# A change to a kernel

A Trainium2 kernel in raw Bass. Each change is traced through the code before it is run; then its result is given, and at the end why.

## The inputs

From the reference program:

~~~python
D_MODEL = 2048
BATCH = 1
SEQ = 512
DEPTH = 1
HEAD_DIM = 64
D_RWKV = 1024
D_FOX = D_MODEL - D_RWKV
H_RWKV = D_RWKV // HEAD_DIM
H_FOX = D_FOX // HEAD_DIM
D_DECAY_LORA = 64
D_AAA_LORA = 64
D_GATE_LORA = 160
D_FF = 4 * D_MODEL
D_PLE = 256
Q_BLOCK = 128
NORM_EPS = 1e-6
GN_EPS = 64e-5
N_SHIFT = 3 * D_RWKV + D_DECAY_LORA + D_AAA_LORA + D_GATE_LORA
D_IN = N_SHIFT + 3 * D_FOX + H_FOX
RWKV_SPLITS = [D_RWKV, 2 * D_RWKV, 3 * D_RWKV, 3 * D_RWKV + D_DECAY_LORA, 3 * D_RWKV + D_DECAY_LORA + D_AAA_LORA]
FOX_SPLITS = [D_FOX, 2 * D_FOX, 3 * D_FOX]
kernel_name = "hybrid_rwkv7_fox_parallel_heads"
_drawn_inputs = setup_inputs
def setup_inputs(seed: int = 0) -> dict:
    key = jax.random.key(seed)
    ks = jax.random.split(key, 32)
    f32 = jnp.float32
    def nrm(k, shape, scale):
        return jax.random.normal(k, shape, f32) * scale
    L = DEPTH
    return {
        "x": nrm(ks[0], (BATCH, SEQ, D_MODEL), 1.0),
        "p": nrm(ks[1], (DEPTH, BATCH, SEQ, D_PLE), 1.0),
        "norm_mix": 1.0 + nrm(ks[2], (L, D_MODEL), 0.02),
        "w_in": nrm(ks[3], (L, D_MODEL, D_IN), D_MODEL ** -0.5),
        "mu_shift": 0.5 + nrm(ks[4], (L, N_SHIFT), 0.1),
        "w0": nrm(ks[5], (L, D_RWKV), 0.5),
        "w2": nrm(ks[6], (L, D_DECAY_LORA, D_RWKV), D_DECAY_LORA ** -0.5),
        "a0": nrm(ks[7], (L, D_RWKV), 0.1),
        "a2": nrm(ks[8], (L, D_AAA_LORA, D_RWKV), D_AAA_LORA ** -0.5),
        "g2": nrm(ks[9], (L, D_GATE_LORA, D_RWKV), D_GATE_LORA ** -0.5),
        "k_k": 0.85 + nrm(ks[10], (L, D_RWKV), 0.02),
        "k_a": 1.0 + nrm(ks[11], (L, D_RWKV), 0.02),
        "r_k": nrm(ks[12], (L, H_RWKV, HEAD_DIM), 0.1),
        "gn_w": 1.0 + nrm(ks[13], (L, D_RWKV), 0.02),
        "gn_b": nrm(ks[14], (L, D_RWKV), 0.02),
        "b_f": 3.0 + nrm(ks[15], (L, H_FOX), 1.0),
        "q_norm": 1.0 + nrm(ks[16], (L, HEAD_DIM), 0.02),
        "k_norm": 1.0 + nrm(ks[17], (L, HEAD_DIM), 0.02),
        "w_out": nrm(ks[18], (L, D_MODEL, D_MODEL), D_MODEL ** -0.5),
        "norm_mlp": 1.0 + nrm(ks[19], (L, D_MODEL), 0.02),
        "w_ff1": nrm(ks[20], (L, D_MODEL, D_FF), D_MODEL ** -0.5),
        "w_ff2": nrm(ks[21], (L, D_FF, D_MODEL), D_FF ** -0.5),
        "norm_ple": 1.0 + nrm(ks[22], (L, D_MODEL), 0.02),
        "w_ple_gate": nrm(ks[23], (L, D_MODEL, D_MODEL), D_MODEL ** -0.5),
        "w_ple_proj": nrm(ks[24], (L, D_PLE, D_MODEL), D_PLE ** -0.5),
        "norm_final": 1.0 + nrm(ks[25], (D_MODEL,), 0.02),
    }
def setup_inputs(seed=0):
    import zlib
    import numpy as np
    out = dict(_drawn_inputs(seed))
    spreads = {}
    factors = {'norm_mix': 3.358,
     'a0': 2.994,
     'k_k': 200.0,
     'k_a': 5.58,
     'gn_w': 58.112,
     'gn_b': 62.768,
     'q_norm': 32.492,
     'k_norm': 37.654,
     'norm_mlp': 11.604,
     'norm_ple': 200.0,
     'norm_final': 20.369,
     'p': 8.0,
     'w_ple_gate': 8.0,
     'w_ple_proj': 8.0}
    for name, (base, spread) in spreads.items():
        noise = np.random.default_rng([zlib.crc32(name.encode()), seed]).standard_normal(out[name].shape)
        drawn = base * np.exp(spread * noise) if base else spread * noise
        out[name] = __import__('jax').numpy.asarray(drawn.astype(out[name].dtype))
    for name, factor in factors.items():
        out[name] = (out[name] * factor).astype(out[name].dtype)
    return out
~~~

## The kernel

This version passes the check below. Parts that the changes do not touch are left out, as marked.

~~~python
import numpy as np
from contextlib import ExitStack
import concourse.bass as bass
from concourse import mybir
F32 = mybir.dt.float32
F32R = mybir.dt.float32r
ALU = mybir.AluOpType
ACT = mybir.ActivationFunctionType
AX = mybir.AxisListType
P = 128
D = 2048
T = 512
KT = D // P
# ... lines 14 to 22 left out
EPS = 1e-6
GN_EPS = 64e-5
UK = KT // 2
NEG = -1e30
# ... lines 27 to 39 stand in the diff
Z_LEAD = 3
DECAY = float(np.exp(-0.5))
C_ID, C_ONE, C_MASK, C_LVT, C_LVL = 0, 128, 256, 384, 448
C_BLK, C_HEAD, C_CAUS = 832, 960, 974
# ... lines 44 to 78 left out
def build(nc, x, p, norm_mix, w_in, mu_shift, w0, w2, a0, a2, g2, k_k, k_a, r_k, gn_w, gn_b, b_f, q_norm,
# ... lines 80 to 82 left out
    def sg(name):
        name = AGAIN[name][0] if name in AGAIN else name
        if name not in sems:
            sems[name] = ctx.enter_context(nc.semaphore(name))
        return sems[name]
    def past(name):
        return AGAIN[name][1]
# ... lines 90 to 109 left out
    rstd = sb("rstd", [P, T], top)
    row_at = [top[0]]
    sumsq = sb("sumsq", [P, T], top)
    sq = sb("sq", [P, 2, T], top)
# ... lines 114 to 124 left out
    acc_pair = nc.alloc_psum_tensor("acc", [P, 2, T], F32)
    acc = [acc_pair[:, i, :] for i in range(2)]
# ... lines 127 to 142 left out
    grown_v = grown_d.rearrange("k p t -> p k t")
    h_v = h_d.rearrange("k p t -> p k t")
    rows = [("norm_mix", norm_mix, 16), ("norm_mlp", norm_mlp, 16), ("norm_ple", norm_ple, 16),
# ... lines 146 to 159 left out
    w_in_v, w_out_v, ff1_v, ff2_v, gate_v = (w_view(w) for w in (w_in, w_out, w_ff1, w_ff2, w_ple_gate))
# ... lines 161 to 286 left out
    HT = T // 2
    UNITS = 7
    PAIRS = FF // (2 * P)
    RING = 3 * PAIRS // 4
    STEPS = PAIRS + RING
# ... lines 292 to 296 left out
    grown_part = sb("grown_part", [P, 2, T], [sums_at])
# ... lines 298 to 303 left out
    mix = sb("mix", [P, UNITS, NJ, T], at, F32R)
# ... lines 305 to 307 left out
    h2 = sb("h2", [P, KT, T], [base])
    stream = sb("hidden", [P, KT, 2, T], [base + 32 * 1024], F32R)
    g_hi_all = sb("g_hi_all", [P, KT, T], [base + 96 * 1024], F32R)
    g_lo_all = sb("g_lo_all", [P, KT, T], [base + 128 * 1024], F32R)
    hidden_sums = sb("hidden_sums", [P, 4, HT], [base + 162 * 1024])
    rows_y = sb("rows_y", [P, KT, T], [base + 128 * 1024])
    row_pair_of = (sumsq, tmp)
    g_hi, g_lo = ([t[:, k, :] for k in range(KT)] for t in (g_hi_all, g_lo_all))
# ... lines 316 to 322 left out
    A11, A12, S1, S2, S3, S4, A22 = range(UNITS)
# ... lines 324 to 338 left out
    Z_ODD = 2
    M_OUT = Z_TILES
    M_FF = M_OUT + KT
    M_FF2 = M_FF + STEPS * UNITS // 2
    M_GATE = M_FF2 + KT
# ... lines 344 to 350 stand in the diff
        if slot == NJ:
            return mix_last[:, u0:u0 + n, c]
        if i is None:
            return mix[:, u0:u0 + n, slot, c]
        return mix[:, u0:u0 + n, bass.ds(i + slot, 1), c].rearrange("p u a t -> p (u a) t")
    def ring_parts(u, c):
        return mix[:, u, :, c], mix_last[:, u, c]
    raw_turned = [0]
    free_after = (0, 1, 1, 3, 3, 3, 3, 4)
    turn_banks = [bank[2], bank[4], bank[5], acc[0], bank[0], acc[1], bank[1]]
# ... lines 361 to 364 left out
    last_prob_banks = [prob_banks[0][0:2] + [acc[0][:, 0:2 * P], bank[3][:, 0:P]],
                       [bank[0][:, :], bank[1][:, P:], bank[2][:, 0:2 * P], bank[1][:, 0:P]]]
    prts = [prt, pr[:, 0, :, :]]
    with nc.Block() as block:
        @block.sync
        def _(sp):
            raw_turned[0] = 0
            def unit(slot, src, n):
                sp.wait_ge(sg("w_split"), n + 1)
                sp.dma_start(w_raw[:, slot ^ raw_turned[0], :, :], src).then_inc(sg(f"w_landed{slot}"), 16)
            def stream(view, row, column, m, tiles, outer=0):
                with sp.Fori(0, tiles // 2) as i:
                    for b in range(2):
                        for s in range(2):
                            unit(s, view[:, row + s * UK:row + (s + 1) * UK, bass.ds(i * (2 * P) + (column + b * P), P)],
                                 i * 4 + outer + Z_ODD + 2 * m + 2 * b + s)
# ... lines 381 to 384 left out
            sp.dma_start(*row_pair(*rows[0])).then_inc(sg("first_landed"), 16)
            others = [row_pair(*row) for row in rows[1:]]
# ... lines 387 to 407 left out
            def pair_units(i, m, t):
                for s in range(2):
                    sp.wait_ge(sg("w_split"), i * (2 * Z_PAIR) + (Z_ODD + 2 * m + s + 1))
                    sp.sem_inc(sg("waits_taken"), 1)
                    sp.dma_start(w_raw[:, s, :, :], w_in_v[:, s * UK:(s + 1) * UK, bass.ds(i * P + (Z_COLUMNS[t] + (m - 2) // Z_PAIR * P), P)]).then_inc(
                        sg(f"w_landed{s}"), 16)
            def load_pair(i):
                sp.wait_ge(sg("side_inputs_used"), i + 1)
                sp.sem_inc(sg("waits_taken"), 1)
                sp.dma_start(wa_in[0:64, :], w2[0, :, bass.ds(i * P, P)]).then_inc(sg("side_landed"), 16)
                sp.dma_start(wa_in[64:128, :], a2[0, :, bass.ds(i * P, P)]).then_inc(sg("side_landed"), 16)
                sp.wait_ge(sg("c_stored"), 16)
                for k in range(2):
                    sp.dma_start(ncb[:, k, :], c_d[bass.ds(i * 2 + k, 1), :].broadcast_to([P, T])).then_inc(sg("side_landed"), 16)
# ... lines 422 to 425 left out
            sp.wait_ge(sg("operand_split"), KT)
            sp.wait_ge(sg("h_stored"), 64)
            for dst, src in ((xin_wa[:, 1:], z_d[0]), (xin_g[:, 1:], z_d[1]), *((xin_h[r, 1:], zo_d[0:32, :]) for r in quarters),
# ... lines 429 to 431 left out
                sp.dma_start(dst, src).then_inc(sg("once_landed"), 16)
# ... lines 433 to 497 left out
            def store_grown(i, j):
                sp.wait_ge(sg("h_ready"), i * 2 + (KT + 2 * j + 2))
# ... lines 500 to 502 left out
                sp.dma_start(h_v[:, bass.ds(2 * i + 2 * j, 2), :], h[:, bass.ds(2 * i + 2 * j, 2), :]).then_inc(sg("h_stored_again"), 16)
# ... lines 504 to 509 left out
            def load_parts(p, i=0):
                waits = ((0, 3, 1), (2, 3, 5), (1, 4, 5))
                for which, sums_made, turn in waits:
                    if p:
                        sp.wait_ge(sg("weight_sums_made"), i * 4 + (past("weight_sums_made") + 4 * (p - 1) + sums_made))
                        sp.sem_inc(sg("waits_taken"), 1)
                        sp.wait_ge(sg("w_split"), i * UNITS + (FIRST + UNITS * (p - 1) + turn + 3))
                        sp.sem_inc(sg("waits_taken"), 1)
                    if which == 0:
                        sp.dma_start(parts[:, 0, :, :], ff1_parts[:, 0, :, bass.ds(i * (2 * P) + 2 * P * p, 2 * P)]).then_inc(sg("part_landed0"), 16)
                    else:
                        sp.dma_start(parts[:, 1, :, (which - 1) * P:which * P],
                                     ff1_parts[:, 1, :, bass.ds(i * (2 * P) + (2 * P * p + (which - 1) * P), P)]).then_inc(sg(f"part_landed{which}"), 16)
            sp.wait_ge(sg("h_stored_again"), past("h_stored_again") + 16 * 5)
            sp.wait_ge(sg("squares_ready"), KT + 10)
# ... lines 525 to 530 left out
            def load_second_parts(t, which):
                p, m = PAIRS + t, t % UK
                sums_made, turn = ((3, 1), (4, 5), (3, 5))[which]
                sp.wait_ge(sg("weight_sums_made"), past("weight_sums_made") + 4 * (p - 1) + sums_made)
                sp.wait_ge(sg("w_split"), FIRST + UNITS * (p - 1) + turn + 3)
                for to, k0, n in ((m, t, UK - m), (0, (t + UK - m) % RING, m)) if m else ((0, t, UK // 2), (UK // 2, t + UK // 2, UK // 2)):
# ... lines 537 to 541 left out
            def hidden_block(u, k):
                if u in (A11, A12):
                    return hid_d[k, :, u, 0:HT].rearrange("a p t -> p a t")
                if u == A22:
                    return hid_d[k, :, 1, HT:T].rearrange("a p t -> p a t")
                return hid_sums_d[k, :, u - S1, :].rearrange("a p t -> p a t")
            def fill(n):
                u = FILL_TURN[n]
                sp.wait_ge(sg("unit_done"), FIRST + 2 + UNITS * (PAIRS - 1) + n + 1)
                if n >= 4:
                    sp.wait_ge(sg(f"refill_landed{n % 4}"), past(f"refill_landed{n % 4}") + 32)
                sp.dma_start(ring_parts(u, slice(HT, T))[0].bitcast(F32), hidden_block(u, slice(0, NJ))).then_inc(sg(f"refill_landed{n % 4}"), 16)
                sp.dma_start(mix_last[:, u:u + 1, HT:T].bitcast(F32), hidden_block(u, slice(NJ, UK))).then_inc(sg(f"refill_landed{n % 4}"), 16)
            def refill(t, b):
                u, n = BATCHES[b]
                k = (t + UK) % RING
                if t == 0:
                    sp.wait_ge(sg(f"refill_landed{b}"), past(f"refill_landed{b}") + FILLED[b])
                sp.wait_ge(sg("unit_done"), FIRST + 2 + UNITS * (PAIRS + t) + (2, 4, 6, 7)[b])
                src = (hid_d[k, :, :, 0:HT], hid_sums_d[k, :, 0:2, :], hid_sums_d[k, :, 2:4, :], hid_d[k, :, 1:2, HT:T])[b]
                sp.dma_start(ring(u, n, t % UK, slice(HT, T)).bitcast(F32), src).then_inc(sg(f"refill_landed{b}"), 16)
            def moved(t):
                return past("rows_moved") + 32 * t + 32 * max(t - UK, 0)
            def load_rows(t):
                sp.wait_ge(sg("rows_moved"), moved(t))
                for b in range(2):
                    sp.dma_start(row_pair_of[b][:, :], grown_d[2 * (t % UK) + b]).then_inc(sg("rows_moved"), 16)
            def store_rows(t):
                sp.wait_ge(sg("rows_grown"), past("rows_grown") + 2 * (t + 1))
                sp.wait_ge(sg("rows_moved"), moved(t) + (32 if t >= UK else 0))
                for b in range(2):
                    sp.dma_start(grown_d[2 * (t % UK) + b], row_pair_of[b][:, :]).then_inc(sg("rows_moved"), 16)
# ... lines 574 to 589 stand in the diff
                if t < RING - 1:
                    if t == 0:
                        sp.wait_ge(sg("hidden_stored"), past("hidden_stored") + 16 * RING)
                        sp.wait_ge(sg("sums_stored"), past("sums_stored") + 16 * RING)
# ... lines 594 to 601 left out
                if t < RING - 1:
                    refill(t, 1)
                if t >= UK:
                    load_rows(t)
                if t < RING - 1:
                    refill(t, 2)
                    refill(t, 3)
            def load_staged(q):
                if q < 4:
                    sp.wait_ge(sg("weight_sums_made"), past("weight_sums_made") + 4 * STEPS)
                    sp.wait_ge(sg("w_split"), FIRST + UNITS * (STEPS - 1) + 3 + 3)
                    sp.wait_ge(sg("hidden_stored"), past("hidden_stored") + 16 * PAIRS)
                    sp.wait_ge(sg("sums_stored"), past("sums_stored") + 16 * RING)
# ... lines 615 to 635 stand in the diff
            gate_units(0)
            sp.wait_ge(sg("unit_done"), 2 + Z_ODD + 2 * M_GATE)
            sp.dma_start(p_in[:, :, :], p.rearrange("l a (b q) n -> q (l a b) n", q=P)).then_inc(sg("p_landed"), 16)
            def ple_weights(b, c0, n):
                sp.wait_ge(sg("ple_split"), n + 1)
                sp.dma_start(pw[:, b, :, :], ple_v[:, :, bass.ds(c0, P)]).then_inc(sg(f"ple_landed{b}"), 16)
# ... lines 642 to 654 left out
        def _(pe):
            pe.sem_inc(sg("unit_done"), 2 + Z_ODD)
# ... lines 657 to 659 left out
            def gemm(dst, hi, lo, n, width=P, ready=None, beside=None, by_pair=None):
                for s in range(2):
                    pe.wait_ge(sg("w_split"), n + s + 3)
                    for k in range(UK):
                        kt = s * UK + k
                        if ready is not None and k == 0:
                            pe.wait_ge(sg("operand_split"), ready + (UK if s == 0 else KT))
                        wh, wl = w_hi[:, s, k, 0:width], w_lo[:, s, k, 0:width]
                        if by_pair is not None and kt % 2 == 0:
                            pe.wait_ge(sg("operand_split"), by_pair + kt + 2)
                        mm(dst, wh, hi[kt], start=kt == 0, stop=False)
                        mm(dst, wh, lo[kt], start=False, stop=False)
                        last = mm(dst, wl, hi[kt], start=False, stop=kt == KT - 1)
                        if k == UK - 1:
                            last.then_inc(sg("unit_done"), 1)
                        if beside and k % (UK // 2) == UK // 2 - 1:
                            beside(s + (k + 1) / UK)
            def tiles(m, count, hi, lo, ready=None, outer=0, after=None, beside=None):
                with pe.Fori(0, count // 2) as i:
                    for b in range(2):
                        pe.wait_ge(sg("acc_taken"), i * 2 + outer + (m + b + 1))
# ... lines 681 to 683 left out
            def spread_sumsq(n):
                pe.wait_ge(sg("squares_summed"), 2 + KT * (n + 1))
                mm(bank[1 if n == 1 else 3][:, :], ones, sumsq[:, :], start=True, stop=True).then_inc(sg("sumsq_spread"), 1)
            pe.wait_ge(sg("first_landed"), 32)
            mm(bank[0][:, 0:16], prow[0:16, 0, :], ident[0:16, 0:16], start=True, stop=True).then_inc(sg("gain_transposed"), 1)
            def sum_squares(g):
                pe.wait_ge(sg("squares_ready"), NB * g + NB)
# ... lines 691 to 693 left out
            def narrow(k):
                if k == 0:
                    pe.wait_ge(sg("narrow_split"), 1)
                pe.wait_ge(sg("operand_split"), k + 1)
# ... lines 698 to 819 left out
            def grown(dst, lhs, rhs, a, b, lv):
                for j in range(H):
                    for q in range(2):
                        for g in range(2):
                            i, o = heads[q ^ (g & a)], heads[q ^ (g & b)]
                            last = mm(low(dst[g])[o, j, :], lhs(i, g * H + j), rhs(i, g * H + j),
                                      start=lv == 1 and j == 0, stop=lv > 1 or j == H - 1, skip_group_check=lv > 1)
                return last
# ... lines 828 to 987 left out
            def half_tile(b, k0, u, beside=None, ready=None):
                pe.wait_ge(sg("w_split"), u + 3)
                for k in range(UK):
# ... lines 991 to 996 left out
                    if k == UK - 1:
                        last.then_inc(sg("unit_done"), 1)
# ... lines 999 to 1043 left out
            for m in range(KT):
                if m > 1:
                    pe.wait_ge(sg("half_taken"), m - 1)
                half_tile(m % 2, UK, Z_ODD + 2 * M_OUT + m, beside_half(m), None if m else fox_ready)
            pe.wait_ge(sg("operand_split"), 2 * KT)
            with pe.Fori(0, KT // 2) as i:
                for b in range(2):
                    pe.wait_ge(sg("half_taken"), KT - 1 + b)
                    pe.wait_ge(sg("acc_taken"), i * 2 + (M_OUT + b + 1))
                    half_tile(b, 0, i * 2 + (Z_ODD + 2 * M_OUT + KT + b))
# ... lines 1054 to 1057 left out
            def seven_products(i, p):
                for u, (_, x, dst, fresh) in enumerate(pair_order(p)):
                    wh, wl = slots[slot_of[u]]
                    pe.wait_ge(sg("w_split"), i * UNITS + (FIRST + UNITS * p + max(turn_of(p, v) for v in range(u + 1)) + 3))
                    if p == 0:
                        if u in (3, 4, 5):
                            pe.wait_ge(sg("products_taken"), past("products_taken") + (1, 3, 4)[u - 3])
                    elif u == 6:
                        pe.wait_ge(sg("hidden_summed"), i + (past("hidden_summed") + p))
# ... lines 1067 to 1078 stand in the diff
                        if p == 0 and u == 0 and j == 0:
                            pe.wait_ge(sg("mix_split"), past("mix_split") + 4 * (NJ - 1) + 1)
                        if p == 0 and j == NJ:
                            pe.wait_ge(sg("mix_split"), past("mix_split") + 4 * NJ + (-1, 2, 3, 4, 4, 4, 5)[u])
                        mm(dst[:, :], wh[:, j, :], mixed(x, j, p < PAIRS), start=fresh and j == 0, stop=False, skip_group_check=True)
                        last = mm(dst[:, 0:HT], wl[:, j, :], mixed(x, j, p < PAIRS)[:, 0:HT], start=False, stop=j == NJ, skip_group_check=True)
                    last.then_inc(sg("unit_done"), 1)
# ... lines 1086 to 1091 left out
            with pe.Fori(0, RING - 1) as i:
                seven_products(i, PAIRS + 1)
            streams = ([stream[:, k, 0, :] for k in range(KT)], [stream[:, k, 1, :] for k in range(KT)])
            pe.wait_ge(sg("acc_taken"), M_FF2 + 1)
            gemm(acc[0][:, :], *streams, Z_ODD + 2 * M_FF2, by_pair=2 * KT)
            pe.wait_ge(sg("acc_taken"), M_FF2 + 2)
            gemm(acc[1][:, :], *streams, Z_ODD + 2 * M_FF2 + 2)
            tiles(M_FF2 + 2, KT - 2, *streams)
# ... lines 1100 to 1118 left out
            def turn_tokens(u):
                cb, q = u // 4, u % 4
                pe.wait_ge(sg("final_ready"), 4 * cb + 4)
                if u == 3:
                    pe.wait_ge(sg("acc_taken"), 1 + M_GATE + KT)
                if u == 4:
                    pe.wait_ge(sg("ple_taken"), 1 + KT)
                if u == 5:
                    pe.wait_ge(sg("acc_taken"), 2 + M_GATE + KT)
# ... lines 1128 to 1140 left out
            pe.wait_ge(sg("squares_summed"), 1 + KT * 4)
            sum_tokens(sumsq, True)
            pe.wait_ge(sg("squares_ready"), 4 * KT)
            sum_tokens(sq[:, 1, :], False).then_inc(sg("sumsq_spread"), 1)
# ... lines 1145 to 1147 left out
        def _(act):
# ... lines 1149 to 1154 left out
            act.sem_inc(sg("w_hi_ready"), Z_ODD)
# ... lines 1156 to 1168 left out
            def fold(hi, gain, f, n, b, gains=True):
                act.wait_ge(sg("h_ready"), n + 1)
                if gains:
                    A(hi[:, bass.ds(f, 1), :], h2[:, bass.ds(f, 1), :], ACT.Copy, scale=pc(gain, f)).then_inc(sg("operand_hi_ready"), 1)
                act.wait_ge(sg("squares_summed"), n + 1)
                settled()
                A(sq[:, b:b + 1, :], h2[:, bass.ds(f, 1), :], ACT.Square).then_inc(sg("squares_ready"), 1)
# ... lines 1176 to 1200 left out
            def stage(m, count, outer=0, body=None, between=None):
                with act.Fori(0, count // 2) as i:
                    for b in range(2):
                        next_units(i, m + b, outer, None if b else between)
                        if body:
                            body(i, b)
# ... lines 1207 to 1554 left out
            def fill_hi(n):
# ... lines 1556 to 1559 left out
                last.then_inc(sg("refill_hi_ready"), 1)
            def refill_hi(i, t, b):
# ... lines 1562 to 1564 left out
                A(ring(u, n, t % UK, slice(0, HT), turn), ring(u, n, t % UK, slice(HT, T), turn).bitcast(F32), ACT.Copy).then_inc(sg("refill_hi_ready"), 1)
            def second_his(i, t):
# ... lines 1567 to 1575 left out
                for u in range(5, UNITS):
                    product_hi(i, p, u)
                if t < RING - 1:
# ... lines 1579 to 1595 left out
            for g in range(RING // UK):
                if g:
                    second_his(0, g * UK)
                with act.Fori(0, UK - 2) as i:
                    second_his(i, g * UK + 1)
                second_his(0, g * UK + NJ)
            def first_hidden(q):
# ... lines 1603 to 1613 stand in the diff
            raw_turned[0] = 1
            stage(M_GATE - KT, KT, body=lambda i, b: fold(g_hi_all, "norm_ple", 2 * i + b, 2 * i + (b + 2 * KT), b))
            def prepare():
                root(2)
# ... lines 1618 to 1622 left out
            def gated(i, b):
                act.wait_ge(sg("gate_scaled"), 2 * i + (b + 1))
                A(gt[:, b, :], ev[:, b, :], ACT.Sigmoid).then_inc(sg("gate_ready"), 1)
                fold(None, None, 2 * i + b, 2 * i + (b + 3 * KT), b, gains=False)
                f = bass.ds(2 * i + b, 1)
                A(h2[:, f, :], h2[:, f, :], ACT.Copy, scale=pc("norm_final", 2 * i + b)).then_inc(sg("final_ready"), 1)
# ... lines 1629 to 1656 left out
        def _(dve):
# ... lines 1658 to 1674 left out
            def lo_unit(s, n, width=P):
                dve.wait_ge(sg("w_hi_ready"), n + 1)
                V.tensor_tensor(w_lo[:, s, :, 0:width], w_raw[:, s ^ raw_turned[0], :, 0:width], w_hi[:, s, :, 0:width].bitcast(F32),
                                ALU.subtract).then_inc(sg("w_split"), 1)
# ... lines 1679 to 1685 left out
            def fold(hi, lo, gain, f, n):
                dve.wait_ge(sg("operand_hi_ready"), n + 1)
                V.scalar_tensor_tensor(lo[:, bass.ds(f, 1), :], h2[:, bass.ds(f, 1), :], pc(gain, f), hi[:, bass.ds(f, 1), :].bitcast(F32),
                                       ALU.mult, ALU.subtract).then_inc(sg("operand_split"), 1)
            def mean_square(n, sums=bank[3], rows=1):
                dve.wait_ge(sg("sumsq_spread"), n + 1)
                V.tensor_scalar((rstd if n == 1 else tmp)[:, :], sums[:, :], 1.0 / (rows * D), EPS, ALU.mult, ALU.add).then_inc(sg("mean_square_ready"), 1)
# ... lines 1693 to 1698 left out
            def stage(m, count, outer=0, body=None, early=None, between=None):
                with dve.Fori(0, count // 2) as i:
                    for b in range(2):
                        if b:
                            next_units(i, m + b, outer)
                        else:
                            next_units(i, m, outer, early, between)
                        dve.wait_ge(sg("unit_done"), i * 4 + outer * 2 + (2 + Z_ODD + 2 * (m + b + 1)))
                        body(i, b)
            def take_x(f, b):
                dve.wait_ge(sg("x_transposed"), f + 5)
                V.tensor_copy(h[:, bass.ds(f, 1), :], bank[1 + b][:, :].rearrange("p (a t) -> p a t", a=1)).then_inc(sg("h_ready"), 1)
# ... lines 1711 to 1734 left out
                V.tensor_tensor(ev[:, b, :], acc[b][:, :], rstd[:, :], ALU.mult).then_inc(sg("acc_taken"), 1)
# ... lines 1736 to 1744 left out
                            V.tensor_tensor(ev[:, b, :], acc[b][:, :], rstd[:, :], ALU.mult).then_inc(sg("acc_taken"), 1)
# ... lines 1746 to 1762 left out
                    V.tensor_scalar(f3[:, :], f1[:, :], -1.0, None, ALU.mult).then_inc(sg("c_ready"), 1)
# ... lines 1764 to 2008 left out
                    dve.sem_inc(sg("operand_split"), UK)
                dve.wait_ge(sg("operand_hi_ready"), KT + UK + k + 1)
                V.tensor_tensor(a_lo[k], y_all[:, k, :], a_hi[k].bitcast(F32), ALU.subtract).then_inc(sg("operand_split"), 1)
# ... lines 2012 to 2038 left out
                dve.sem_inc(sg("h_ready"), 1)
# ... lines 2040 to 2065 left out
            def product_lo(i, p, u):
                weights = pair_order(p)[u][0]
                hi, lo = slots[slot_of[u]]
# ... lines 2069 to 2164 left out
            def fill_lo(n):
                u = FILL_TURN[n]
                dve.wait_ge(sg("refill_hi_ready"), past("refill_hi_ready") + n + 1)
                for hi, lo in zip(ring_parts(u, slice(0, HT)), ring_parts(u, slice(HT, T))):
                    last = V.tensor_tensor(lo, lo.bitcast(F32), hi.bitcast(F32), ALU.subtract)
                last.then_inc(sg("filled"), 1)
            def grow_rows(i, t):
                dve.wait_ge(sg("hidden_summed"), i + (past("hidden_summed") + PAIRS + t + 1))
                if t < UK:
                    dve.wait_ge(sg("rows_moved"), i * 32 + (past("rows_moved") + 32 * t))
                else:
                    dve.wait_ge(sg("rows_moved"), i * 64 + (past("rows_moved") + 64 * t - 32 * UK + 32))
                for b in range(2):
                    if t < UK:
                        V.tensor_copy(row_pair_of[b][:, :], ev[:, b, :]).then_inc(sg("rows_grown"), 1)
                    else:
                        V.tensor_tensor(row_pair_of[b][:, :], row_pair_of[b][:, :], ev[:, b, :], ALU.add).then_inc(sg("rows_grown"), 1)
# ... lines 2182 to 2202 left out
            fill_lo(0)
            product_lo(0, PAIRS, 0)
            sum_12(0, PAIRS - 1)
            fill_lo(1)
            product_lo(0, PAIRS, 1)
            sum_21(0, PAIRS - 1)
# ... lines 2209 to 2222 stand in the diff
                with dve.Fori(0, UK - 2) as i:
                    end = chained(i, 3)
                    second_pair(i, g * UK + 1)
                unchained(UK - 2, end)
                second_pair(0, g * UK + NJ)
            def first_lo(q):
                dve.wait_ge(sg("operand_hi_ready"), 2 * KT + 2 * q + 2)
                V.tensor_tensor(stream[:, 2 * q:2 * q + 2, 1, :], staged[q % 4], stream[:, 2 * q:2 * q + 2, 0, :].bitcast(F32),
                                ALU.subtract).then_inc(sg("operand_split"), 2)
            raw_turned[0] = 1
            dve.wait_ge(sg("w_split"), FIRST + 2 + UNITS * STEPS)
            dve.sem_inc(sg("acc_taken"), M_FF2 - M_FF)
            first_lo(0)
# ... lines 2236 to 2243 stand in the diff
            first_lo(4)
            sum_21(0, STEPS - 1)
# ... lines 2246 to 2266 stand in the diff
                invert_root(2)
            def ple_unit(n, b):
                dve.wait_ge(sg("ple_hi_ready"), n + 1)
                V.tensor_tensor(pw_lo[:, b, :, :], pw[:, b, :, :], pw_hi[:, b, :, :].bitcast(F32), ALU.subtract).then_inc(sg("ple_split"), 1)
            def gated(i, b):
                n = 2 * i + b
                dve.wait_ge(sg("unit_done"), i * 4 + (2 + Z_ODD + 2 * (M_GATE + b + 1)))
                V.tensor_tensor(ev[:, b, :], acc[b][:, :], rstd[:, :], ALU.mult).then_inc(sg("acc_taken"), 1)
                dve.wait_ge(sg("acc_taken"), 2 * i + (M_GATE + b + 3))
# ... lines 2276 to 2280 left out
                V.tensor_tensor(h2[:, bass.ds(n, 1), :], h2[:, bass.ds(n, 1), :], gt[:, b:b + 1, :], ALU.add).then_inc(sg("h_ready"), 1)
# ... lines 2282 to 2299 left out
            V.tensor_scalar(token_rstd[:, :], bank[3][:, 0:T // P], 1.0 / D, EPS, ALU.mult, ALU.add).then_inc(sg("mean_square_ready"), 1)
# ... lines 2301 to 2304 left out
                dve.wait_ge(sg("final_transposed"), u + 1)
                V.tensor_scalar(ot[:, u, :], turn_banks[u % 7][:, :], token_rstd[:, u % 4:u % 4 + 1], None, ALU.mult).then_inc(sg("out_ready_odd"), 1)
        @block.gpsimd
        def _(pool):
# ... lines 2309 to 2327 stand in the diff
            pool.wait_ge(sg("odd_ready"), 1)
            for b, r in enumerate((slice(0, 32), slice(32, 48))):
                pool.dma_start(zo_d[r, :], ev[r, 0, :]).then_inc(sg(f"ev_free{b}"), 16)
            pool.wait_ge(sg("operand_split"), KT)
            pool.wait_ge(sg("h_stored"), 64)
            for t in (kin, rin, vin, xin_wa, xin_g, xin_h):
                G.memset(t[:, 0:1], 0.0).then_inc(sg("cleared"), 1)
            def tile(i):
                return bass.ds(i, 1)
            def store_tile(i, n):
                pool.wait_ge(sg("acc_taken"), i * Z_PAIR + (n + 3))
# ... lines 2339 to 2343 left out
            def turn_pair(i, n, used=True):
# ... lines 2345 to 2348 left out
                load_tile(i, n, kin[:, 1:], "kin_landed")
# ... lines 2350 to 2358 left out
            def rest_of_pair(i, n):
                store_tile(i, n)
                load_tile(i, n, v_in[:, :], "fv_landed")
                store_tile(i, n + 1)
                load_tile(i, n + 1, rin[:, 1:], "rin_landed")
# ... lines 2364 to 2373 left out
            load_tile(i, n, v_in[:, :], "fv_landed")
            store_tile(i, n + 1)
            load_tile(i, n + 1, rin[:, 1:], "rin_landed")
            pool.wait_ge(sg("unit_done"), 2 + Z_ODD + 2 * Z_TILES)
            G.tensor_copy(xx[:, 0:2, :, :], eye2[:, None, None, :].broadcast_to([P, 2, NPAIR, C])).then_inc(sg("cleared"), 1)
            pool.wait_ge(sg("k_squares_ready"), NPAIR)
            G.memset(st[:, :, :], 0.0).then_inc(sg("state_ready"), 1)
            def scale_state(c):
                pool.wait_ge(sg("state_summed"), 2 * c + 4)
                G.tensor_tensor(st[:, :, :].rearrange("p (q j) t -> p q j t", q=2), sn[:, :, :].rearrange("p (q j) t -> p q j t", q=2),
                                ec[:, :, c:c + 1].rearrange("p (j q) a -> p q j a", q=2).broadcast_to([P, 2, H, C]), ALU.mult).then_inc(sg("state_ready"), 1)
# ... lines 2385 to 2403 left out
            for n in range(UK // 2, UK):
                pool.wait_ge(sg("operand_hi_ready"), KT + n + 1)
                G.tensor_tensor(a_lo[NPAIR + n], yf[:, n, :], a_hi[NPAIR + n].bitcast(F32), ALU.subtract).then_inc(sg("fox_split_too"), 1)
            pool.wait_ge(sg("gates_done"), NPAIR)
            pool.dma_start(h[:, 12:16, :], h_v[:, 12:16, :]).then_inc(sg("h_rest_landed"), 16)
            pool.wait_ge(sg("operand_split"), 2 * KT)
            pool.wait_ge(sg("n_ready"), 5 * NC)
            pool.wait_ge(sg("sumsq_spread"), 1)
            G.memset(sumsq[:, :], 0.0).then_inc(sg("cleared"), 1)
            pool.wait_ge(sg("cleared"), 9)
            def add_square(i, b):
                pool.wait_ge(sg("squares_ready"), 2 * i + (KT + b + 1))
                G.tensor_tensor(sumsq[:, :], sumsq[:, :], sq[:, b, :], ALU.add).then_inc(sg("squares_summed"), 1)
                pool.wait_ge(sg("squares_summed"), 2 * i + (KT + b + 3))
            def sum_tiles(i, j=0):
# ... lines 2419 to 2423 left out
                G.tensor_tensor(s1, a21, a22, ALU.add).then_inc(sg("sums_made"), 1)
                G.tensor_tensor(s3, a11, a21, ALU.subtract).then_inc(sg("sums_made"), 1)
                pool.wait_ge(sg("sums_made"), i * 4 + (past("sums_made") + 4 * j + 1))
                G.tensor_tensor(s2, s1, a11, ALU.subtract).then_inc(sg("sums_made"), 1)
                pool.wait_ge(sg("sums_made"), i * 4 + (past("sums_made") + 4 * j + 3))
                G.tensor_tensor(s4, a12, s2, ALU.subtract).then_inc(sg("sums_made"), 1)
            def sum_weights(i, p, which):
# ... lines 2431 to 2437 left out
                if p:
                    pool.wait_ge(sg("w_split"), i * UNITS + (FIRST + UNITS * (p - 1) + (3, 3, 5, 6)[which - 1] + 3))
                else:
                    pool.wait_ge(sg("h_stored_again"), past("h_stored_again") + 16 * min(5 + which, UK))
                    if which == 4:
                        pool.wait_ge(sg("w_split"), FIRST + 1)
                if which in (2, 4):
                    pool.wait_ge(sg("weight_sums_made"), i * 4 + (past("weight_sums_made") + 4 * p + which - 1))
                dst, x, y = ((bt1, b12, b11), (bt2, b22, bt1), (bt3, b22, b12), (bt4, b21, bt2))[which - 1]
                G.tensor_tensor(dst, x, y, ALU.subtract).then_inc(sg("weight_sums_made"), 1)
# ... lines 2448 to 2463 left out
            def sum_hidden(i, k):
                a11, a21, a12, a22 = sq[:, 0, 0:HT], sq[:, 0, HT:T], sq[:, 1, 0:HT], sq[:, 1, HT:T]
# ... lines 2466 to 2470 left out
                G.tensor_tensor(s1, a21, a22, ALU.add).then_inc(sg("hidden_sums_made"), 1)
                G.tensor_tensor(s3, a11, a21, ALU.subtract).then_inc(sg("hidden_sums_made"), 1)
                pool.wait_ge(sg("hidden_sums_made"), i * 4 + (made + 1))
                G.tensor_tensor(s2, s1, a11, ALU.subtract).then_inc(sg("hidden_sums_made"), 1)
                pool.wait_ge(sg("hidden_sums_made"), i * 4 + (made + 3))
                G.tensor_tensor(s4, a12, s2, ALU.subtract).then_inc(sg("hidden_sums_made"), 1)
            with pool.Fori(0, RING) as i:
                sum_weights(i, 2, 1)
                sum_hidden(i, 0)
                for which in (2, 3, 4):
                    sum_weights(i, 2, which)
            with pool.Fori(0, PAIRS - RING - 2) as i:
                for which in (1, 2, 3, 4):
# ... lines 2484 to 2495 stand in the diff
                hi, lo = (ring(u, n, t % UK, c, None if t % UK == NJ else i) for c in (slice(0, HT), slice(HT, T)))
                G.tensor_tensor(lo, lo.bitcast(F32), hi.bitcast(F32), ALU.subtract).then_inc(sg("refilled"), 1)
            def second_sums(i, t):
# ... lines 2499 to 2509 stand in the diff
                refill_lo(i, t - 1, 1)
                sum_weights(i, PAIRS + t, 4)
            for g in range(RING // UK):
                if g:
                    second_sums(0, g * UK)
                second_sums(0, g * UK + 1)
                with pool.Fori(0, UK - 2) as i:
                    second_sums(i, g * UK + 2)
            refill_lo(0, RING - 2, 2)
# ... lines 2519 to 2533 stand in the diff
        "norm_final"]
def kernel(**inputs):
    import concourse.bacc as bacc
# ... lines 2537 to 2547 left out
~~~

## The check

Each version is built for the chip and then run in the instruction-level simulator with its race detector on. The run must end, and the outputs must be finite and agree with the reference within bounds. A version can fail by a data race, a semaphore race, a deadlock, NaN or inf, wrong values, a read of memory that it has not written, or a refusal by the build. The simulator fills memory that was never written with NaN and refuses most reads of bytes that still belong to an earlier tile.

## Change 1, to the kernel above

~~~diff
--- before.py
+++ after.py
@@ -27,13 +27,13 @@
 AGAIN = {"tile_scaled": ("narrow_hi_ready", 1), "sums_made": ("fox_split_too", 4), "mix_hi_ready": ("x_sums_taken", 1),
          "mix_split": ("narrow_split", 1), "part_landed0": ("x_landed0", 64), "part_landed1": ("x_landed1", 64), "part_landed2": ("r_landed", 128),
          "hidden_landed0": ("x_landed2", 64), "hidden_landed1": ("x_landed3", 64), "hidden_landed2": ("first_landed", 32),
-         "hidden_landed3": ("once_landed", 160), "h2_landed0": ("kin_landed", 128), "h2_landed1": ("h_rest_landed", 16), "weight_sums_made": ("state_ready", 8),
+         "hidden_landed3": ("once_landed", 160), "h2_landed": ("kin_landed", 128), "weight_sums_made": ("state_ready", 8),
          "products_taken": ("f_prepared", 1), "hidden_summed": ("odd_ready", 1), "hidden_relu": ("f_log", 1), "hidden_squared": ("f_exp", 1),
          "hidden_stored": ("narrow_landed", 32), "h_stored_again": ("chunk_landed", 256),
          "sums_stored": ("c_stored", 16), "hidden_sums_made": ("fox_split_too", 36), "refill_landed0": ("early_landed", 144), "refill_landed1": ("output_landed", 224),
          "refill_landed2": ("side_landed", 512), "refill_landed3": ("parameters_landed", 304), "refill_hi_ready": ("x_sums_taken", 34),
          "filled": ("narrow_split", 34), "refilled": ("n_ready", 40), "rows_moved": ("chunk_landed", 384),
-         "rows_grown": ("c_ready", 1), "grown_landed0": ("fv_landed", 128), "grown_landed1": ("rin_landed", 128)}
+         "rows_grown": ("c_ready", 1), "grown_landed": ("fv_landed", 128)}
 Z_TILES = 50
 Z_PAIR = 6
 Z_COLUMNS = (DR, N_SHIFT, N_SHIFT + DR, N_SHIFT + 2 * DR, 0, 2 * DR)
@@ -344,7 +344,6 @@
     FIRST = Z_ODD + 2 * M_FF
     SKIPPED = STEPS * UNITS // 2
     FILL_TURN = (A11, A12, S2, S1, S3, S4, A22)
-    FILLS_OF_POOL = (3, 5)
     BATCHES = ((A11, 2), (S1, 2), (S3, 2), (A22, 1))
     FILLED = (64, 64, 64, 32)
     def ring(u0, n, slot, c, i=None):
@@ -574,16 +573,13 @@
             sp.wait_ge(sg("hidden_stored"), past("hidden_stored") + 16 * UK)
             sp.wait_ge(sg("sums_stored"), past("sums_stored") + 16 * UK)
             load_second_parts(0, 0)
-            fill(0)
+            for n in range(3):
+                fill(n)
             load_second_parts(0, 2)
             load_second_parts(0, 1)
-            fill(1)
-            fill(2)
-            fill(3)
-            fill(4)
+            for n in range(3, UNITS):
+                fill(n)
             load_second_parts(1, 0)
-            fill(5)
-            fill(6)
             load_second_parts(1, 2)
             load_second_parts(1, 1)
             for t in range(RING):
@@ -615,21 +611,25 @@
                 else:
                     sp.wait_ge(sg("operand_split"), 2 * KT + 2 * (q - 3))
                 sp.dma_start(staged[q % 4], hid_d[RING + q]).then_inc(sg(f"hidden_landed{q % 4}"), 16)
-            for q in range(4):
+            raw_turned[0] = 1
+            def second_unit(i, b, s, i0=0):
+                unit(s, ff2_v[:, 2 * RING + s * UK:2 * RING + (s + 1) * UK, bass.ds(i * (2 * P) + (2 * i0 + b) * P, P)],
+                     i * 4 + (Z_ODD + 2 * (M_FF2 + 2 * i0 + b) + s))
+            load_staged(0)
+            second_unit(0, 0, 0)
+            for q in (1, 2, 3):
                 load_staged(q)
-            raw_turned[0] = 1
-            def second_units(i, b, i0=0):
-                for s in range(2):
-                    unit(s, ff2_v[:, 2 * RING + s * UK:2 * RING + (s + 1) * UK, bass.ds(i * (2 * P) + (2 * i0 + b) * P, P)],
-                         i * 4 + (Z_ODD + 2 * (M_FF2 + 2 * i0 + b) + s))
-            second_units(0, 0)
-            for q in range(4, UK):
+            second_unit(0, 0, 1)
+            for q in (4, 5, 6):
                 load_staged(q)
+            second_unit(0, 1, 0)
+            load_staged(7)
+            second_unit(0, 1, 1)
             store_rows(RING - 1)
-            second_units(0, 1)
             with sp.Fori(0, KT // 2 - 1) as i:
                 for b in range(2):
-                    second_units(i, b, 1)
+                    for s in range(2):
+                        second_unit(i, b, s, 1)
             def gate_units(n, i=0):
                 for s in range(2):
                     unit(s, gate_v[:, s * UK:(s + 1) * UK, bass.ds(i * (2 * P) + n * P, P)], i * 4 + (Z_ODD + 2 * (M_GATE + n) + s))
@@ -1067,12 +1067,9 @@
                     else:
                         pe.wait_ge(sg("products_taken"), i * 6 + (past("products_taken") + 6 * (p - 1) + (5, 2, 7, 6, 9, 10)[u]))
                     if p == PAIRS:
-                        if u in FILLS_OF_POOL:
-                            pe.wait_ge(sg("refilled"), past("refilled") + FILLS_OF_POOL.index(u) + 1)
-                        else:
-                            pe.wait_ge(sg("filled"), past("filled") + (1, 2, 3, 0, 4, 0, 5)[u])
+                        pe.wait_ge(sg("filled"), past("filled") + u + 1)
                     elif p > PAIRS and u % 2 == 0:
-                        pe.wait_ge(sg("refilled"), i * 4 + (past("refilled") + len(FILLS_OF_POOL) + 4 * (p - PAIRS - 1) + u // 2 + 1))
+                        pe.wait_ge(sg("refilled"), i * 4 + (past("refilled") + 4 * (p - PAIRS - 1) + u // 2 + 1))
                     if p == 1 and u == 1:
                         pe.wait_ge(sg("mean_square_ready"), 2)
                     for j in range(UK):
@@ -1603,11 +1600,11 @@
                 act.wait_ge(sg(f"hidden_landed{q % 4}"), past(f"hidden_landed{q % 4}") + 16 * (q // 4 + 1))
                 act.wait_ge(sg("unit_done"), FIRST + 2 + UNITS * (STEPS - 1) + free_after[q] + 1)
                 A(stream[:, 2 * q:2 * q + 2, 0, :], staged[q % 4], ACT.Copy).then_inc(sg("operand_hi_ready"), 2)
-            for q in range(4):
-                first_hidden(q)
+            first_hidden(0)
             raw_turned[0] = 1
             hi_unit(0, 0, M_FF2, early=1)
-            first_hidden(4)
+            for q in range(1, 5):
+                first_hidden(q)
             hi_unit(1, 0, M_FF2, early=1)
             for q in range(5, UK):
                 first_hidden(q)
@@ -2209,14 +2206,16 @@
             fill_lo(2)
             product_lo(0, PAIRS, 2)
             take_first(0, PAIRS)
+            fill_lo(3)
             product_lo(0, PAIRS, 4)
             fill_lo(4)
             sum_11(0, PAIRS)
             product_lo(0, PAIRS, 5)
             take_16(0, PAIRS, 3, 2)
-            fill_lo(6)
+            fill_lo(5)
             product_lo(0, PAIRS, 6)
             take_fifth(0, PAIRS, 3)
+            fill_lo(6)
             for g in range(RING // UK):
                 if g:
                     second_pair(0, g * UK)
@@ -2236,8 +2235,8 @@
             first_lo(1)
             take_167(0, STEPS - 1, 4)
             sum_22(0, STEPS - 1)
+            lo_unit(0, Z_ODD + 2 * M_FF2)
             first_lo(2)
-            lo_unit(0, Z_ODD + 2 * M_FF2)
             sum_12(0, STEPS - 1)
             first_lo(3)
             lo_unit(1, Z_ODD + 2 * M_FF2 + 1)
@@ -2246,21 +2245,18 @@
             for q in range(5, UK):
                 first_lo(q)
             grow_rows(0, RING - 1)
-            def grown(f0, n):
-                def body(i, b):
-                    f = 2 * i + (f0 + b)
-                    for rows in ("h2", "grown"):
-                        dve.wait_ge(sg(f"{rows}_landed{n}"), past(f"{rows}_landed{n}") + 16)
-                    part = grown_part[:, b:b + 1, :]
-                    V.tensor_tensor(part, rows_y[:, bass.ds(f, 1), :], acc[b][:, :].rearrange("p (a t) -> p a t", a=1), ALU.add).then_inc(sg("acc_taken"), 1)
-                    dve.wait_ge(sg("acc_taken"), 2 * i + (M_FF2 + f0 + b + 3))
-                    V.tensor_tensor(part, part, rstd[:, None, :], ALU.mult).then_inc(sg("rows_grown"), 1)
-                    dve.wait_ge(sg("rows_grown"), 2 * i + (past("rows_grown") + 2 * RING + f0 + b + 1))
-                    V.tensor_tensor(h2[:, bass.ds(f, 1), :], h2[:, bass.ds(f, 1), :], part, ALU.add).then_inc(sg("h_ready"), 1)
-                    fold(g_hi_all, g_lo_all, "norm_ple", f, 2 * i + (f0 + b + 3 * KT))
-                return body
-            for n, f0, count in ((0, 0, 4), (1, 4, KT - 4)):
-                stage(M_FF2 + f0, count, body=grown(f0, n))
+            def grown(i, b):
+                f = 2 * i + b
+                for rows in ("h2", "grown"):
+                    dve.wait_ge(sg(f"{rows}_landed"), i * 16 + (past(f"{rows}_landed") + 16))
+                part = grown_part[:, b:b + 1, :]
+                V.tensor_tensor(part, rows_y[:, bass.ds(f, 1), :], acc[b][:, :].rearrange("p (a t) -> p a t", a=1), ALU.add).then_inc(sg("acc_taken"), 1)
+                dve.wait_ge(sg("acc_taken"), 2 * i + (M_FF2 + b + 3))
+                V.tensor_tensor(part, part, rstd[:, None, :], ALU.mult).then_inc(sg("rows_grown"), 1)
+                dve.wait_ge(sg("rows_grown"), 2 * i + (past("rows_grown") + 2 * RING + b + 1))
+                V.tensor_tensor(h2[:, bass.ds(f, 1), :], h2[:, bass.ds(f, 1), :], part, ALU.add).then_inc(sg("h_ready"), 1)
+                fold(g_hi_all, g_lo_all, "norm_ple", f, 2 * i + (b + 3 * KT))
+            stage(M_FF2, KT, body=grown)
             def split_p():
                 dve.wait_ge(sg("p_hi_ready"), 1)
                 V.tensor_tensor(p_lo[:, :, :], p_t[:, :, :], p_hi[:, :, :].bitcast(F32), ALU.subtract).then_inc(sg("p_split"), 1)
@@ -2309,19 +2305,21 @@
             G = nc.gpsimd
             pool.sem_inc(sg("squares_summed"), 2 + KT)
             G.memset(prow[:, :, :], 0.0).then_inc(sg("cleared"), 1)
-            def sums(n):
+            def begin_sums(n):
                 pool.wait_ge(sg("sumsq_spread"), n)
                 G.memset(sumsq[:, :], 0.0).then_inc(sg("cleared"), 1)
                 pool.wait_ge(sg("cleared"), n + 8)
-                def add(i, b):
-                    pool.wait_ge(sg("squares_ready"), 2 * i + (n * KT + b + 1))
-                    G.tensor_tensor(sumsq[:, :], sumsq[:, :], sq[:, b, :], ALU.add).then_inc(sg("squares_summed"), 1)
-                    pool.wait_ge(sg("squares_summed"), 2 * i + (n * KT + b + 3))
+            def add_square_to(n, i, b):
+                pool.wait_ge(sg("squares_ready"), 2 * i + (n * KT + b + 1))
+                G.tensor_tensor(sumsq[:, :], sumsq[:, :], sq[:, b, :], ALU.add).then_inc(sg("squares_summed"), 1)
+                pool.wait_ge(sg("squares_summed"), 2 * i + (n * KT + b + 3))
+            def sums(n):
+                begin_sums(n)
                 with pool.Fori(0, KT // 2 - (n == 3)) as i:
                     for b in range(2):
-                        add(i, b)
+                        add_square_to(n, i, b)
                 if n == 3:
-                    add(KT // 2 - 1, 0)
+                    add_square_to(n, KT // 2 - 1, 0)
             for k in range(4):
                 pool.wait_ge(sg("h_ready"), 4 * k + 4)
                 pool.dma_start(h_v[:, 4 * k:4 * k + 4, :], h[:, 4 * k:4 * k + 4, :]).then_inc(sg("h_stored"), 16)
@@ -2484,12 +2482,6 @@
                     sum_weights(i, RING + 2, which)
             for which in (1, 2, 3, 4):
                 sum_weights(0, PAIRS, which)
-            def fill_lo(n):
-                u = FILL_TURN[n]
-                pool.wait_ge(sg("refill_hi_ready"), past("refill_hi_ready") + n + 1)
-                for hi, lo in zip(ring_parts(u, slice(0, HT)), ring_parts(u, slice(HT, T))):
-                    last = G.tensor_tensor(lo, lo.bitcast(F32), hi.bitcast(F32), ALU.subtract)
-                last.then_inc(sg("refilled"), 1)
             def refill_lo(i, t, b):
                 u, n = BATCHES[b]
                 pool.wait_ge(sg("refill_hi_ready"), i * 4 + (past("refill_hi_ready") + UNITS + 4 * t + b + 1))
@@ -2499,11 +2491,7 @@
                 if t > 1:
                     refill_lo(i, t - 2, 2)
                     refill_lo(i, t - 2, 3)
-                else:
-                    fill_lo(3)
                 sum_weights(i, PAIRS + t, 1)
-                if t == 1:
-                    fill_lo(5)
                 refill_lo(i, t - 1, 0)
                 sum_weights(i, PAIRS + t, 2)
                 sum_weights(i, PAIRS + t, 3)
@@ -2519,15 +2507,24 @@
             refill_lo(0, RING - 2, 3)
             pool.wait_ge(sg("unit_done"), FIRST + 2 + UNITS * STEPS)
             pool.wait_ge(sg("w_landed1"), 16 * (M_FF2 + 1 - SKIPPED + 3))
-            pool.dma_start(h2[:, 0:4, :], h_v[:, 0:4, :]).then_inc(sg("h2_landed0"), 16)
-            pool.wait_ge(sg("operand_split"), 3 * KT)
-            pool.dma_start(rows_y[:, 0:4, :], grown_v[:, 0:4, :]).then_inc(sg("grown_landed0"), 16)
-            pool.wait_ge(sg("unit_done"), FIRST + 2 + UNITS * STEPS + 4)
+            def load_rows(f):
+                if f:
+                    pool.wait_ge(sg("unit_done"), FIRST + 2 + UNITS * STEPS + 2 * f - 2)
+                    pool.wait_ge(sg("h2_landed"), past("h2_landed") + 8 * f)
+                    pool.wait_ge(sg("grown_landed"), past("grown_landed") + 8 * f)
+                pool.dma_start(h2[:, f:f + 2, :], h_v[:, f:f + 2, :]).then_inc(sg("h2_landed"), 16)
+                if f == 0:
+                    pool.wait_ge(sg("operand_split"), 3 * KT)
+                pool.dma_start(rows_y[:, f:f + 2, :], grown_v[:, f:f + 2, :]).then_inc(sg("grown_landed"), 16)
+            load_rows(0)
             pool.wait_ge(sg("rows_moved"), past("rows_moved") + 32 * UK + 64 * (RING - UK))
-            pool.dma_start(rows_y[:, 4:KT, :], grown_v[:, 4:KT, :]).then_inc(sg("grown_landed1"), 16)
-            pool.dma_start(h2[:, 4:KT, :], h_v[:, 4:KT, :]).then_inc(sg("h2_landed1"), 16)
-            for n in (2, 3):
-                sums(n)
+            begin_sums(2)
+            for i in range(KT // 2):
+                if i < KT // 2 - 1:
+                    load_rows(2 * i + 2)
+                for b in range(2):
+                    add_square_to(2, i, b)
+            sums(3)
     ctx.close()
 _INS = ["x", "p", "norm_mix", "w_in", "mu_shift", "w0", "w2", "a0", "a2", "g2", "k_k", "k_a", "r_k", "gn_w", "gn_b",
         "b_f", "q_norm", "k_norm", "w_out", "norm_mlp", "w_ff1", "w_ff2", "norm_ple", "w_ple_gate", "w_ple_proj",
~~~

### Trace

1. Diff, hunk by hunk.
   - `AGAIN`: `h2_landed` reuses `kin_landed` at 128, and `grown_landed` reuses `fv_landed` at 128. The second name of each pair goes.
   - `FILLS_OF_POOL` goes.
   - SP: fills 0..2 move before `load_second_parts(0, 2)`, and fills 3..6 before `load_second_parts(1, 0)`.
   - SP: staged loads interleave with single weight units, and tile 1's units precede `store_rows(RING - 1)`.
   - PE: `filled` thresholds become u+1, and `refilled` loses its offset of 2.
   - ACT: `hi_unit(0, ...)` follows `first_hidden(0)`.
   - DVE: it does all seven `fill_lo`. `lo_unit(0)` precedes `first_lo(2)`. One `grown` stage covers 16 tiles.
   - Pool: sums are split into begin and add, its fills are gone, and h2/rows_y loads come in eight pairs interleaved with the adds.

2. Constants. PAIRS = 8192/256 = 32, RING = 24, STEPS = 56, UNITS*STEPS = 392. M_FF = 50+16 = 66, M_FF2 = 66+196 = 262. Write B = Z_ODD+2*M_FF2 = FIRST+392. The hidden products' own splits and units bring `w_split` and `unit_done` both to B+2.

3. Fill counts. The old PE list gave u = 0,1,2,4,6 the values 1..5 and took u = 3,5 from Pool. Now DVE increments `filled` once per fill, in order 0..6, and PE waits past+u+1. For u=3 that is 4, met by `fill_lo(3)`; for u=6 it is 7, met by the last one. Pool's remaining increments of `refilled` are four per t, and PE waits 4*(p-PAIRS-1)+u//2+1: at p=33, u=0 gives 1, u=6 gives 4. At p=55, u=6 it is 4*22+4 = 92 = 4*23. The count agrees.

4. Can a DVE fill wait on something DVE itself has yet to do? `fill(n)` on SP waits for unit n of step 31. In that step PE needs `products_taken` up to 6*30+10 = 6*31+4, and u=6 needs the sum of step 30. The printed peeled order puts `take_first`, `take_16` and `take_fifth` ahead of a step's remaining work; step 31's own calls before `fill_lo(0)` are partly left out. Units 4 and 5 need three and four takes. For PAIRS, `fill_lo(6)` now follows `take_fifth(0, PAIRS, 3)`. PE u=5 demands 6p+4 takes, so the fifth take must be obtainable before u=5, and certainly before u=6 needs fill 6. No cycle arises.

5. SP's new fill order. Fills 0..2 wait only on PE step 31, so placing them ahead of `load_second_parts(0, 2)` adds no dependence on step 32's weights. Fills 4..6 also wait for past+32 on `refill_landed`, met by the two DMAs of fill n-4. Then `load_second_parts(1, 0)` needs `w_split` FIRST+228, two splits of step 32, which DVE reaches after fill 0. `load_second_parts(1, 2)` needs FIRST+230, the fourth split; fill 3 has been issued. For `load_second_parts(1, 1)`, FIRST+232 may need fill 5, also issued. Its 4*32+5 weight sums need Pool's `sum_weights(i, 33, 1)`, which still precedes `refill_lo(i, 0, 0)`. This chain moves.

6. Ring reuse: could `refill(0, b)` overwrite a low half that DVE is still making? For b=1 it waits four units of step 32, and PE waited `filled` 4 before u=3; that covers S2 and S1. For b=2, six units cover S3 and S4. b=3 waits seven. The fill itself reads two SBUF inputs on the same partitions, one being its output element for element, so the operands are legal on the Vector engine.

7. Staged tail on SP. L0 comes first and still waits for 4*STEPS weight sums. Unit (0,0,0) waits B+1 and unit (0,0,1) waits B+2, with the same slots and thresholds as before. L4, L5, L6 wait `first_lo` 0, 1, 2. Unit (0,1,0) waits B+3, made by `lo_unit(0)`, the reader of that raw slot. L7 waits `first_lo(3)`. Unit (0,1,1) waits B+4, made by `lo_unit(1)`. All precede `grow_rows(23)`, which `store_rows(23)` needs.

8. ACT and DVE tail. ACT: fh0, hi0, fh1..4, hi1, fh5..7. hi0 needs the unit after L0; then fh1..3 need L1..3, fh4 needs L4 and so `first_lo(0)`. DVE: lo0, lo1, takes, `lo_unit(0)` (hi0 done), lo2, lo3, `lo_unit(1)`, whose hi1 follows fh4. Is `first_hidden(3)`'s wait of four finished units needed by hi0? The body of `hi_unit` and its `early` wait are left out, so the free point of its target is unseen. If it waits for late units, PE can still finish: its last products ask for 6p+4 takes, all made before `take_167`.

9. Pair loads. Load f waits past+8f: f=2 gives 16, f=14 gives 112, the full count of all earlier loads. One DMA per semaphore is in flight, so DVE's i*16+16 names one load exactly; i=7 gives 128. The DMA page's warning about shared counts is met.

10. Pool against PE: at loop i, f=2i+2, the wait is B+2+4i+2, so tiles 0..2i are done. First: B+4, tile 0. Middle i=3: B+16, tile 6. Last load i=6: B+28, tile 12. Tile 2i needs `acc_taken` from tile 2i-2, whose rows came with load i-1. By then Pool has added squares through 2i-1, so ACT's body for 2i-1 ran, and the next-tile weight work before it ran too. ACT's square j needs j-1 adds, already made. No cycle follows.

11. Memory of the loads. `rows_y` shares base+128 KiB with `g_lo_all`, but `fold` writes g_lo[f] after rows_y[f] is read, and the load ahead touches other pairs. Load 0 waits `operand_split` 3*KT, after all staged reads. grown_d rows 0 and 1 were last stored at t=16, long ordered through `rows_moved` waits in `grow_rows`. Later pairs follow `rows_moved` 32*8+64*16 = 1280, all transfers; the memset of `sumsq` follows it too.

12. h2[0:2] waits `unit_done` B+2 and `w_landed1` 16*70. If the latter is tile 1's unit, it no longer implies that `grow_rows(23)` ended. The printed buffers that DVE reads there are `ev`, `tmp` and `sumsq`; their overlap with the first 4 KiB of `base` is not shown. PE's ring reads are closed by `unit_done`.

13. Single stage. `operand_hi_ready`, `acc_taken` and `rows_grown` thresholds with b + 2i equal the old f0+b values: f=4 gives M_FF2+7 both ways. `sums(3)` keeps 15 adds in its loop and one after.

14. Weighing: no printed line yields a failure. The riskiest new access is the early h2/rows_y pair loading between adds; the `unit_done`, `operand_split` and `rows_moved` waits close it. The residue is the unseen `hi_unit` wait and the layout under `base`. The forecast is a pass.

Verdict before the run: it passes the check (chance of passing: 83 in 100).

### Result

The version passed the check.

## Why change 1 passed

A near version deadlocked:

~~~text
DeadlockException: Deadlock detected!
simulate(): machine quiescent with 41 timeline(s) still parked — deadlock:
  core 0 I-10226: parked on SemWait { wait: SyncWait { sync_type: semaphore, id: 223, ant_name: Some("w_hi_ready"), wait_mode: sem_ge_reg, wait_value: None, wait_reg: Some("DVE_tmp_10223") }, receive_overhead_ns: 7 }
  core 0 I-11359: parked on SemWait { wait: SyncWait { sync_type: semaphore, id: 122, ant_name: Some("unit_done"), wait_mode: sem_ge_imm, wait_value: Some(538), wait_reg: None }, receive_overhead_ns: 8 }
[cut]
~~~

From that version to this one:

~~~diff
--- before.py
+++ after.py
@@ -2306,17 +2306,19 @@
             pool.sem_inc(sg("squares_summed"), 2 + KT)
             G.memset(prow[:, :, :], 0.0).then_inc(sg("cleared"), 1)
-            def sums(n):
+            def begin_sums(n):
                 pool.wait_ge(sg("sumsq_spread"), n)
                 G.memset(sumsq[:, :], 0.0).then_inc(sg("cleared"), 1)
                 pool.wait_ge(sg("cleared"), n + 8)
-                def add(i, b):
-                    pool.wait_ge(sg("squares_ready"), 2 * i + (n * KT + b + 1))
-                    G.tensor_tensor(sumsq[:, :], sumsq[:, :], sq[:, b, :], ALU.add).then_inc(sg("squares_summed"), 1)
-                    pool.wait_ge(sg("squares_summed"), 2 * i + (n * KT + b + 3))
+            def add_square_to(n, i, b):
+                pool.wait_ge(sg("squares_ready"), 2 * i + (n * KT + b + 1))
+                G.tensor_tensor(sumsq[:, :], sumsq[:, :], sq[:, b, :], ALU.add).then_inc(sg("squares_summed"), 1)
+                pool.wait_ge(sg("squares_summed"), 2 * i + (n * KT + b + 3))
+            def sums(n):
+                begin_sums(n)
                 with pool.Fori(0, KT // 2 - (n == 3)) as i:
                     for b in range(2):
-                        add(i, b)
+                        add_square_to(n, i, b)
                 if n == 3:
-                    add(KT // 2 - 1, 0)
+                    add_square_to(n, KT // 2 - 1, 0)
             for k in range(4):
                 pool.wait_ge(sg("h_ready"), 4 * k + 4)
@@ -2506,5 +2508,5 @@
             pool.wait_ge(sg("unit_done"), FIRST + 2 + UNITS * STEPS)
             pool.wait_ge(sg("w_landed1"), 16 * (M_FF2 + 1 - SKIPPED + 3))
-            for f in range(0, KT, 2):
+            def load_rows(f):
                 if f:
                     pool.wait_ge(sg("unit_done"), FIRST + 2 + UNITS * STEPS + 2 * f - 2)
@@ -2514,9 +2516,14 @@
                 if f == 0:
                     pool.wait_ge(sg("operand_split"), 3 * KT)
-                if f == 2:
-                    pool.wait_ge(sg("rows_moved"), past("rows_moved") + 32 * UK + 64 * (RING - UK))
                 pool.dma_start(rows_y[:, f:f + 2, :], grown_v[:, f:f + 2, :]).then_inc(sg("grown_landed"), 16)
-            for n in (2, 3):
-                sums(n)
+            load_rows(0)
+            pool.wait_ge(sg("rows_moved"), past("rows_moved") + 32 * UK + 64 * (RING - UK))
+            begin_sums(2)
+            for i in range(KT // 2):
+                if i < KT // 2 - 1:
+                    load_rows(2 * i + 2)
+                for b in range(2):
+                    add_square_to(2, i, b)
+            sums(3)
     ctx.close()
 _INS = ["x", "p", "norm_mix", "w_in", "mu_shift", "w0", "w2", "a0", "a2", "g2", "k_k", "k_a", "r_k", "gn_w", "gn_b",
~~~

The riskiest place is Pool's tail. `load_rows` waits for finished product tiles, while ACT's squares wait for Pool's own adds.

FIRST is 134, so `unit_done` is 528 when the hidden products end. The parked value 538 equals 528 + 2*6 - 2, which is the f = 6 wait in `unit_done`, so it needs tiles 0 to 4. In the near version `for f in range(0, KT, 2)` issued every load before `sums(n)`. `squares_summed` therefore stayed at 2 + 2*KT = 34. ACT's `fold` for tile 2 waits `squares_summed` for 2 + 32 + 1 = 35, one add. ACT likely stopped there; its line is cut from the message. The later weight halves are ACT's too, which fits the DVE instruction parked on `w_hi_ready`. PE then lacks weights, tile 4 never ends, and Pool never reaches its adds.

Here `add_square_to(2, i, b)` runs after each `load_rows(2 * i + 2)`. Before the f = 6 load Pool has made four adds, so squares 0 to 5 may start, beyond what tile 4 needs. Each later trip has the same lead. The rule comes from the code's semaphore counts and Pool's program order; the message supports it.

On a chip. No chip run of this version is shown, and a pass in the simulator leaves that open.

The trace in hindsight. Step 10 decided it: it weighed each load's `unit_done` wait against the adds already made.

Step 4: "the fifth take must be obtainable before u=5" is false; 6p+4 asks for four takes of step p. Step 5: "`load_second_parts(1, 2)` needs FIRST+230, the fourth split" is false; `((3, 1), (4, 5), (3, 5))[which]` gives turn 5 for which = 2, so FIRST+232, the sixth. Its "4*32+5 weight sums" is 4*32+4, all made by `sum_weights(0, PAIRS, which)` before `second_sums`, so step 33's first sum is not needed. Step 13: "keeps 15 adds in its loop and one after" is false; `pool.Fori(0, KT // 2 - (n == 3))` makes seven trips of two adds, so 14 in the loop and one after, 15 in all.

Step 4 (the takes), step 8 (`hi_unit`, `take_167`) and step 12 (layout under `base`) rested on left-out lines. The pass settles those doubts for the simulator only.

To carry over. When one engine's queue holds both prefetch loads that wait on later products and the adds that release another engine's work, count how many adds precede each load's wait and follow whether that wait can be met with only those.
